# A change to a kernel

A Trainium2 kernel in raw Bass. Each change is traced through the code before it is run; then its result is given, and at the end why.

## The inputs

From the reference program:

~~~python
D_MODEL = 1024
BATCH = 1
SEQ = 128
DEPTH = 2
DEC_BATCH = 1
DEC_SEQ = 512
PAST_LEN = 128
GRID_W = 64
ROPE_THETA = 10000.0
NORM_EPS = 1e-6
Q_BLOCK = 128
NEG_INF = -1e30
DIFF_HEADS = 4
DIFF_QK_DIM = 64
DIFF_V_DIM = 2 * DIFF_QK_DIM
MLA_HEADS = 8
MLA_Q_RANK = 384
MLA_KV_RANK = 256
MLA_NOPE_DIM = 64
MLA_ROPE_DIM = 32
MLA_V_DIM = 64
AB_IN_SIZES = (DIFF_HEADS * 2 * DIFF_QK_DIM, DIFF_HEADS * 2 * DIFF_QK_DIM, DIFF_HEADS * DIFF_V_DIM,
               MLA_Q_RANK, MLA_KV_RANK, MLA_ROPE_DIM)
AB_IN = sum(AB_IN_SIZES)
AB_OUT = DIFF_HEADS * DIFF_V_DIM + MLA_HEADS * MLA_V_DIM
SWA_HEADS = 16
SWA_KV_HEADS = 4
SWA_GROUP = SWA_HEADS // SWA_KV_HEADS
SWA_HEAD_DIM = 64
WINDOW = 128
SWA_OUT = SWA_HEADS * SWA_HEAD_DIM
SWA_IN = SWA_OUT + 2 * SWA_KV_HEADS * SWA_HEAD_DIM
N_EXPERTS = 16
N_GROUPS = 4
EXPERTS_PER_GROUP = N_EXPERTS // N_GROUPS
TOP_K = 2
D_EXPERT = 256
N_AB_LAYERS = (DEPTH + 1) // 2
N_SWA_LAYERS = DEPTH // 2
F32 = jnp.float32
~~~

The reference program's inputs, by name, type and shape:

~~~text
x_prompt: float32 [1, 128, 1024]
x_sample: float32 [1, 512, 1024]
cache_diff_k: float32 [1, 1, 128, 4, 2, 64]
cache_diff_v: float32 [1, 1, 128, 4, 128]
cache_mla_ckv: float32 [1, 1, 128, 256]
cache_mla_krope: float32 [1, 1, 128, 32]
cache_swa_k: float32 [1, 1, 128, 4, 64]
cache_swa_v: float32 [1, 1, 128, 4, 64]
c: float32 [1, 1024]
c_ctx: float32 [1024]
ada_w: float32 [2, 1024, 6144]
ada_b: float32 [2, 6144]
norm1_g: float32 [2, 1024]
norm2_g: float32 [2, 1024]
final_norm_g: float32 [1024]
ab_w_in: float32 [1, 1024, 2208]
diff_lambda: float32 [1, 4, 64]
diff_subln_g: float32 [1, 128]
mla_q_norm_g: float32 [1, 384]
mla_w_qb: float32 [1, 384, 768]
mla_kv_norm_g: float32 [1, 256]
mla_w_kvb: float32 [1, 256, 1024]
ab_w_out: float32 [1, 1024, 1024]
swa_w_in: float32 [1, 1024, 1536]
swa_sink: float32 [1, 16]
swa_w_out: float32 [1, 1024, 1024]
router_w: float32 [1024, 16]
router_bias: float32 [16]
moe_w_gate: float32 [2, 16, 1024, 256]
moe_w_up: float32 [2, 16, 1024, 256]
moe_w_down: float32 [2, 16, 256, 1024]
~~~

## The kernel

This version passes the check below. Parts that the changes do not touch are left out, as marked.

~~~python
import math
from contextlib import ExitStack
import numpy as np
import concourse.bass as bass
from concourse import mybir
F32 = mybir.dt.float32
I32 = mybir.dt.int32
ALU = mybir.AluOpType
ACT = mybir.ActivationFunctionType
AX_X = mybir.AxisListType.X
P = 128
D = 1024
KC = D // P
MT = 5
PROMPT = 4
KT = 6
CACHE_KT, PROMPT_KT = 4, 5
# ... lines 18 to 22 left out
NG, EPG = 4, 4
# ... lines 24 to 28 left out
KB = 256
# ... lines 30 to 60 left out
def attention_units(l):
    heads = [("diff", h) for h in range(8)] + [("mla", h) for h in range(8)] if l == 0 else \
        [("swa", h) for h in range(16)]
    units = []
    for p in range(len(heads) // 2):
        for m in range(MT):
            for kind, h in heads[2 * p:2 * p + 2]:
                if m == PROMPT:
                    kts = [PROMPT_KT]
                elif kind == "swa":
# ... lines 71 to 73 left out
                units.append((kind, m, h, kts))
    return units
def pieces(kts):
    out = []
    for j, t in enumerate(kts):
# ... lines 79 to 83 left out
def build(nc, x_prompt, x_sample, cache_diff_k, cache_diff_v, cache_mla_ckv, cache_mla_krope, cache_swa_k,
# ... lines 85 to 88 left out
    with ExitStack() as ctx:
        def sb(name, shape, dt=F32):
            return ctx.enter_context(nc.sbuf_tensor(name, shape, dt))
        def sem(name):
            return ctx.enter_context(nc.semaphore(name))
        def per_layer(name):
            return [sem(f"{name}_l{l}") for l in range(2)]
        def scratch(name, shape, dt=F32):
            return nc.dram_tensor(name, shape, dt, kind="Internal").ap()
        class Repeated:
            def __init__(self, name, total):
                self.sem, self.total = sem(name), total
            def at(self, l, n):
                return l * self.total + n
        ps = ctx.enter_context(nc.psum_tensor("ps", [P, 8, 512], F32))
        X = sb("x_rows", [P, MT * D])
        H = sb("region_h", [P, 20 * KB])
        A = sb("region_a", [P, 80 * KB])
# ... lines 107 to 110 left out
        def view(region, at, *dims):
            v = region[:, at:at + int(np.prod(dims))]
            names = "abcd"[:len(dims)]
            if len(dims) > 1:
                v = v.rearrange(f"p ({' '.join(names)}) -> p {' '.join(names)}", **dict(zip(names[1:], dims[1:])))
            return v
# ... lines 117 to 123 left out
        w_in = view(A, 0, KC, AB_IN)
        qaT = view(A, KC * AB_IN, 4, MT * P)
        qbT = view(A, 0, MH, MT * P)
        kbT = view(A, 20 * KB, MH, NKEY)
        vb = view(A, 44 * KB, KT, 512)
        w_swa = view(A, 0, KC, SWA_IN)
        w_swao = view(A, 48 * KB, KC, D)
        ada_ring = [[view(R, i * 16 * KB, KC, 512) for i in range(3)] for R in (B, A)]
# ... lines 132 to 146 left out
        rmul = [view(ST, (2 + i) * P, P) for i in range(2)]
        arow = [view(ST, (4 + i) * P, P) for i in range(2)]
        acol = [view(ST, (6 + i) * P, 96) for i in range(2)]
        ada_out = [[view(A, KC * AB_IN + i * 512, 512) for i in range(2)], [view(ST, 8 * KB + i * 512, 512) for i in range(2)]]
        junk = view(ST, 4 * KB, D)
        qrow = view(ST, 0, 512)
        krow = view(ST, 2 * KB, 512)
        rtmp = view(ST, 4 * KB, 512)
        rtmp2 = view(ST, 6 * KB, 512)
        qlrow = view(ST, 8 * KB, QL)
        cvrow = view(ST, 8 * KB + QL, CKV + KR)
        qbrow = [view(ST, 0, 768), view(ST, 8 * KB, 768)]
        qsrow = view(ST, 0, D)
        ksrow = view(ST, 8 * KB, 4, 2, 64)
        prow = [view(ST, i * SW, SW) for i in range(3)]
        pT = [view(ST, 3 * SW + i * SW, MT, P) for i in range(2)]
        gate = [view(G, i * D, D) for i in range(2)]
        xn = [gate, [view(ST, 0, D), view(ST, 8 * KB, D)]]
        bc = [view(A, at * KB, 4, D) for at in (56, 0)]
        xg = [[view(A, at * KB + i * D, D) for i in range(2)] for at in (72, 16)]
        xgT = [[view(A, at * KB + i * D, KC, P) for i in range(2)] for at in (48, 24)]
        yr = [view(H, i * D, D) for i in range(2)]
        aT = [view(H, 8 * KB + i * 2 * P, 2 * P) for i in range(2)]
        ebuf = [view(H, 10 * KB + i * 2 * P, 2 * P) for i in range(2)]
        slot_lo = view(H, 0, 2 * MT, P)
        hit = view(H, 5 * KB, NT, E)
        slot_ge, slot_hi = view(H, 5 * KB + NT * E, 2 * MT, NT), view(H, 8 * KB, 2 * MT, NT)
        slotf, slotd, slotn = (view(H, 10 * KB + i * 2 * MT, 2 * MT) for i in range(3))
        rt = [12 * KB]
        def route_tmp(*dims):
            at = rt[0]
            rt[0] += int(np.prod(dims))
            assert rt[0] <= 20 * KB
            return view(H, at, *dims)
        sel, prod, o1, o2, mask = (route_tmp(MT, NG, EPG) for _ in range(5))
        pairs = route_tmp(MT * NG, 6)
        gs, goh, ing, ing2, oh1, oh2, eqt = (route_tmp(MT, 4) for _ in range(7))
        mx5 = route_tmp(MT)
        tot, cum, pref, slot = (route_tmp(MT, E) for _ in range(4))
        cnt, ntile, ends, starts = (route_tmp(E) for _ in range(4))
        thr_hit = route_tmp(E, MT)
        le_hit = route_tmp(E, E)
# ... lines 189 to 194 stand in the diff
        cex = sb("cond_exp", [P, 2, KC])
        csil = sb("cond_silu", [P, 2, KC])
        gcols = sb("gain_cols", [P, 4])
        rw = sb("router_w_sb", [P, KC, E])
        rbias = sb("router_bias_sb", [P, E])
        sink8 = sb("sink8", [P, 16])
        lam = sb("lam", [P, 8])
        ss = sb("sum_squares", [P, 16])
        var = sb("variance", [P, 16])
        rstd = sb("rstd", [P, 16])
        mhalf = sb("minus_half", [P, 16])
        nmx = sb("neg_max", [P, 4])
        mxs = sb("row_max", [P, 4])
        rsum = sb("row_sum", [P, 4])
        rrec = sb("row_rec", [P, 4])
        orow = sb("head_rows", [P, 2, P])
        osq = sb("head_squares", [P, P])
        scores = sb("scores", [P, MT, E])
        wsel = sb("wsel", [P, 4, MT])
        slots = sb("slots", [P, 2, MT], I32)
        eidf = sb("eid_f", [P, NT])
        eidi = sb("eid_i", [P, NT], I32)
        idall = sb("slot_ids", [P, NT], I32)
        idt = [sb(f"slot_ids_now{i}", [P, 1], I32) for i in range(2)]
        ada_rows = scratch("ada_rows", [2, 2, 6 * D])
        h2_dram = scratch("h2_rows", [MT * P, D])
        y_dram = scratch("expert_rows", [NT * P, D])
        ld_cst, ld_c, ld_x, ld_x2, ld_small, ld_mod = (sem(n) for n in ("ld_cst", "ld_c", "ld_x", "ld_x2", "ld_small", "ld_mod"))
        ld_ada = [sem(f"ld_ada{i}") for i in range(3)]
        ld_win, ld_lat, ld_cache, ld_vcache = (sem(n) for n in ("ld_win", "ld_lat", "ld_cache", "ld_vcache"))
# ... lines 225 to 240 stand in the diff
        ld_bc = Repeated("ld_bc", 64)
        s_ss = Repeated("s_ss", MT)
        s_var = Repeated("s_var", MT)
        s_rstd = Repeated("s_rstd", MT)
        s_xn = Repeated("s_xn", MT)
        s_n1t = Repeated("s_n1t", MT)
        s_n1a = Repeated("s_n1a", MT)
        s_n1d = Repeated("s_n1d", MT)
# ... lines 249 to 260 stand in the diff
        s_x = Repeated("s_mixT", UNITS // 2)
        s_xe = Repeated("s_mixed", UNITS // 2)
        s_op = Repeated("s_outproj", 2 * MT)
        s_oped = Repeated("s_outevac", 2 * MT)
        s_xup = Repeated("s_xup", MT)
        s_n2ss = Repeated("s_n2ss", MT)
        s_n2var = Repeated("s_n2var", MT)
        s_n2r = Repeated("s_n2r", MT)
        s_h2 = Repeated("s_h2", MT)
        s_n2t = Repeated("s_n2t", MT)
        s_n2a = Repeated("s_n2a", MT)
        s_n2d = Repeated("s_n2d", MT)
# ... lines 273 to 296 left out
        s_mt, s_gu, s_dn, s_xea, s_xed, s_ex, s_mc, s_act, s_yea, s_yed, s_idc, s_comb = (
            per_layer(n) for n in ("s_moeT", "s_gateup", "s_down", "s_xTa", "s_xTd", "s_moeexp", "s_moechain",
                                   "s_moeact", "s_yea", "s_yed", "s_idcopy", "s_combined"))
# ... lines 300 to 311 left out
        scale_of = {"diff": 64 ** -0.5, "mla": MQ ** -0.5, "swa": 64 ** -0.5}
# ... lines 313 to 319 left out
        def q_of(l, u):
            kind, m, h, _ = u
            half = slice((h % 2) * 64, (h % 2) * 64 + 64)
            if kind == "mla":
                return qbT[0:MQ, h, m * P:(m + 1) * P]
            return (qaT if kind == "diff" else qsT)[half, h // 2, m * P:(m + 1) * P]
        def k_of(l, u, kt, n):
            kind, m, h, _ = u
            half = slice((h % 2) * 64, (h % 2) * 64 + 64)
            cols = slice(kt * P, (kt + n) * P)
            if kind == "mla":
                return kbT[0:MQ, h, cols]
            return kaT[half, h // 2, cols] if kind == "diff" else ksT[half, h // 4, cols]
        def v_of(l, u, kt):
            kind, m, h, _ = u
            if kind == "diff":
                return vd[:, kt, (h // 2) * P:(h // 2 + 1) * P]
            return vb[:, kt, h * 64:(h + 1) * 64] if kind == "mla" else vs[:, kt, (h // 4) * 64:(h // 4 + 1) * 64]
        def score_row(u, w):
            return ps[:, 2 * (u % 3):2 * (u % 3) + 2, :].rearrange("p a b -> p (a b)")[:, 0:w]
        def probs_t(u, j):
            return ps[:, 6, j * P:(j + 1) * P] if j < 4 else ps[:, 2 * (u % 3) + 1, P:2 * P]
        def v_width(u):
            return P if u[0] == "diff" else 64
# ... lines 344 to 349 left out
        def _(sp):
            sp.dma_start(cin[:, 0, :], c_s.rearrange("a (p k) -> p (a k)", k=KC)).then_inc(ld_c, 16)
            sp.dma_start(cin[:, 1, :], c_ctx.rearrange("(p k) -> p k", k=KC)).then_inc(ld_c, 16)
            def ada_addends(l):
                for q in range(2):
                    sp.dma_start(radd[l][48 * q:48 * q + 48, :], ada_b[l].rearrange("(j p) -> j p", p=P)).then_inc(ld_mod, 16)
                    for j, n, g in ((0, 1, None), (1, 1, norm1_g), (2, 2, None), (4, 1, norm2_g), (5, 1, None)):
                        at = 48 * q + 8 * j
                        src = consts[0:8 * n, C_ONE:C_ONE + P] if g is None else g[l].rearrange("(j p) -> j p", p=P)
                        sp.dma_start(rmul[l][at:at + 8 * n, :], src).then_inc(ld_mod, 16)
            def ada_weights(l, first, end):
                for i in range(12 * l + first, 12 * l + end):
# ... lines 362 to 384 left out
            def load_rows(dst, l, j, s):
                for q in range(2):
                    sp.dma_start(dst[q], row_bc(ada_rows[l, q:q + 1, j * D:(j + 1) * D])).then_inc(s, 16)
            load_rows(gate, 0, 2, ld_gate.sem)
            sp.wait_ge(s_abrow, MT)
            sp.wait_ge(s_aba, 3 * MT)
            sp.wait_ge(s_abd, 2 * MT)
            sp.dma_start(new_diff_k.rearrange("a b s h t d -> s (a b h t d)"), krow).then_inc(s_about, 16)
            sp.dma_start(new_diff_v.rearrange("a b s h d -> s (a b h d)"), vd[:, PROMPT_KT, :]).then_inc(s_about, 16)
            sp.dma_start(new_mla_ckv.rearrange("a b s d -> s (a b d)"), cvrow[:, 0:CKV]).then_inc(s_about, 16)
            sp.dma_start(new_mla_krope.rearrange("a b s d -> s (a b d)"), cvrow[:, CKV:]).then_inc(s_about, 16)
            sp.wait_ge(s_kvp, 14)
# ... lines 397 to 403 stand in the diff
                if l == 0:
# ... lines 405 to 411 stand in the diff
                    sp.wait_ge(s_comb[0], MT)
                    sp.dma_start(w_swao, swa_w_out[0].rearrange(kp, p=P)).then_inc(ld_wout.sem, 16)
                    for t in range(2):
                        sp.dma_start(cache_k.rearrange("p (h t d) -> p h t d", t=2, d=64)[:, :, t, :],
                                     cache_swa_k.rearrange("a b s h d -> s (a b h) d")).then_inc(ld_scache, 16)
                    sp.dma_start(vs[:, CACHE_KT, :], cache_swa_v.rearrange("a b s h d -> s (a b h d)")).then_inc(ld_scache, 16)
                    sp.wait_ge(s_n1t.sem, s_n1t.at(1, MT))
                    sp.wait_ge(s_adast, 32)
                    load_rows(gate, 1, 2, ld_gate.sem)
                    sp.wait_ge(s_swrow, MT)
                    sp.dma_start(new_swa_k.rearrange("a b s h d -> s (a b h) d"), ksrow[:, :, 0, :]).then_inc(s_swout, 16)
                    sp.dma_start(new_swa_v.rearrange("a b s h d -> s (a b h d)"), vs[:, PROMPT_KT, :]).then_inc(s_swout, 16)
                    sp.wait_ge(s_swp, 3 * MT)
                    for w, j in enumerate((4, 3)):
# ... lines 426 to 482 left out
        def _(act):
            act.wait_ge(ld_c, 32)
            nc.scalar.activation(cex[:], cin[:], ACT.Exp, scale=-1.0).then_inc(s_cexp, 1)
            act.dma_start(sqj[:, 0:256], row_bc(diff_lambda.rearrange("l a d -> l (a d)"))).then_inc(ld_small, 16)
# ... lines 487 to 510 left out
            def ada_rows_out(l, first, end):
                for i in range(12 * l + first, 12 * l + end):
# ... lines 513 to 522 left out
            nc.scalar.activation(lam[:, 2:4], lam[:, 0:2], ACT.Exp).then_inc(s_lamx, 1)
# ... lines 524 to 531 left out
            def ab_transposed(m):
                act.wait_ge(s_abt, 4 * m + 2)
                kt = PROMPT_KT if m == PROMPT else m
                nc.scalar.activation(kaT[:, :, kt * P:(kt + 1) * P], ps[:, 1, :].rearrange("p (c t) -> p c t", c=4),
# ... lines 536 to 541 left out
            for m in range(MT):
# ... lines 543 to 546 left out
                nc.scalar.activation(sqj[:, 0:QL], ps[:, 4 + n % 4, 0:QL], ACT.Square, accum_out=ss[:, 8:9])\
# ... lines 548 to 550 left out
                nc.scalar.activation(sqj[:, 0:CKV], ps[:, 4 + (n + 1) % 4, 0:CKV], ACT.Square, accum_out=ss[:, 9:10])\
# ... lines 552 to 560 left out
                kt = PROMPT_KT if m == PROMPT else m
                nc.scalar.activation(vd[:, kt, :], ps[:, 4 + (n + 4) % 4, :], ACT.Copy).then_inc(s_aba, 1)
# ... lines 563 to 574 left out
                m, half = divmod(j, 2)
                if m >= 2 and half == 0:
                    act.wait_ge(s_qbt, 2 * (m - 1))
                act.wait_ge(s_qbp, j + 1)
                nc.scalar.activation(qbrow[m % 2][:, half * 384:(half + 1) * 384], ps[:, 4 + j % 4, 0:384], ACT.Copy)\
                    .then_inc(s_qba, 1)
                if half and m:
                    qb_transposed(m - 1)
            qb_transposed(MT - 1)
            for kt in range(KT):
                act.wait_ge(s_kvp, 2 * kt + 1)
                nc.scalar.activation(vb[:, kt, :], ps[:, 4 + (2 * kt) % 4, :], ACT.Copy).then_inc(s_kva, 1)
            def attention(l):
# ... lines 588 to 594 stand in the diff
                        act.wait_ge(s_x.sem, s_x.at(l, j + 1))
                        dst = hT[:, chunk, m * P:(m + 1) * P]
                        if kind == "diff":
                            ins = nc.scalar.activation(dst, ps[:, 7, P:2 * P], ACT.Copy, scale=lam[:, 5:6])
# ... lines 599 to 608 stand in the diff
                        kind, m, h, kts = U[i]
# ... lines 610 to 620 stand in the diff
                            .then_inc(s_p.sem, 1)
            def norm2(l):
                for m in range(MT + 3):
                    if m < MT:
                        act.wait_ge(s_xup.sem, s_xup.at(l, m + 1))
                        if m:
                            act.wait_ge(s_n2ss.sem, s_n2ss.at(l, m))
                        nc.scalar.activation(junk, x_rows[:, m, :], ACT.Square, accum_out=ss[:, m:m + 1])\
                            .then_inc(s_n2ss.sem, 1)
                    if 2 <= m <= MT + 1:
                        act.wait_ge(s_n2t.sem, s_n2t.at(l, m - 1))
                        nc.scalar.activation(xgT[l][m % 2][:, 0:4, :],
                                             ps[:, 4, :].rearrange("p (c t) -> p c t", c=4), ACT.Copy)\
# ... lines 634 to 638 left out
            def experts(l):
# ... lines 640 to 657 left out
                gathered(0, 1)
                with act.Fori(0, NP - 1) as i:
                    silu(i, 1)
                    gathered(i + 1, 0)
                    out_rows(i, 0)
                    silu(i + 1, 0)
                    gathered(i + 1, 1)
                    out_rows(i, 1)
                silu(NP - 1, 1)
                gathered(NP, 0)
                out_rows(NP - 1, 0)
                silu(NP, 0)
# ... lines 670 to 677 stand in the diff
            for m in range(MT + 2):
                if m < MT:
                    first_weighted(0, m)
                if 1 <= m <= MT:
                    act.wait_ge(s_comb[0], m)
                    square_sum(1, m - 1)
                if m >= 2:
                    norm1_evac(1, m - 2)
            def sw_transposed(m, kt):
                if kt != CACHE_KT:
                    act.wait_ge(s_swt, 3 * m + 1)
                    nc.scalar.activation(qsT[:, 0:4, m * P:(m + 1) * P], ps[:, 0, :].rearrange("p (c t) -> p c t", c=4),
                                         ACT.Copy).then_inc(s_swta, 1)
                    act.wait_ge(s_swt, 3 * m + 3)
                else:
                    act.wait_ge(s_swt, 3 * MT + 1)
                nc.scalar.activation(ksT[:, :, kt * P:(kt + 1) * P], ps[:, 2, :].rearrange("p (c t) -> p c t", c=4),
                                     ACT.Copy).then_inc(s_swta, 1)
            for m in range(MT):
                sw_transposed(m, PROMPT_KT if m == PROMPT else m)
            sw_transposed(MT, CACHE_KT)
# ... lines 699 to 706 stand in the diff
                if m < MT:
                    first_weighted(1, m)
                if m:
                    act.wait_ge(s_comb[1], m)
                    if m > 1:
                        act.wait_ge(s_fss, m - 1)
                    nc.scalar.activation(junk, x_rows[:, m - 1, :], ACT.Square, accum_out=ss[:, m - 1:m]).then_inc(s_fss, 1)
        @block.gpsimd
        def _(pool):
            nc.gpsimd.memset(mhalf[:], -0.5).then_inc(s_filled, 1)
            pool.wait_ge(s_filled, 1)
            def inverse_root(at, n, ready, value, done):
# ... lines 719 to 767 left out
        def _(dve):
            steps = [0]
            def link(*instructions):
                for ins in instructions:
                    ins.then_inc(chain_d, 1)
                    steps[0] += 1
                dve.wait_ge(chain_d, steps[0])
            tt = nc.vector.tensor_tensor
            ts = nc.vector.tensor_scalar
            dve.wait_ge(s_cexp, 1)
            link(ts(cex[:], cex[:], 1.0, None, ALU.add))
            link(nc.vector.reciprocal(cex[:], cex[:]))
            tt(csil[:], cin[:], cex[:], ALU.mult).then_inc(s_csil, 1)
            dve.wait_ge(ld_small, 9 * 16)
            l4 = sqj[:, 0:256].rearrange("p (a b d) -> p a b d", a=2, b=2)
            link(tt(sqj[:, 256:384].rearrange("p (a d) -> p a d", a=2), l4[:, :, 0, :], l4[:, :, 1, :], ALU.mult))
            nc.vector.tensor_reduce(lam[:, 0:2], sqj[:, 256:384].rearrange("p (a d) -> p a d", a=2), AX_X, ALU.add)\
                .then_inc(s_lamp, 1)
            dve.wait_ge(s_lamx, 1)
            link(tt(lam[:, 4:5], lam[:, 3:4], lam[:, 2:3], ALU.subtract))
            link(ts(lam[:, 4:5], lam[:, 4:5], -LAMBDA_INIT, None, ALU.add))
            link(ts(lam[:, 5:6], gcols[:, 3:4], 1.0 - LAMBDA_INIT, None, ALU.mult))
            link(ts(sink8[:], sink8[:], 8.0, None, ALU.mult))
            def variance(at, n, width, *, out):
                ts(var[:, at:at + n], ss[:, at:at + n], 1.0 / width, EPS, ALU.mult, ALU.add).then_inc(out, 1)
# ... lines 793 to 795 left out
            def ada(l):
# ... lines 797 to 801 left out
                link(nc.vector.scalar_tensor_tensor(out=arow[l][0:96, :], in0=ps[0:96, 2 + l, 0:P],
                                                    scalar=cst[0:96, C_SCL:C_SCL + 1], in1=radd[l][0:96, :],
                                                    op0=ALU.add, op1=ALU.add))
# ... lines 805 to 807 left out
            def normed(l, m):
# ... lines 809 to 811 left out
                ts(xn[l][m % 2], x_rows[:, m, :], rstd[:, m:m + 1], None, ALU.mult).then_inc(s_xn.sem, 1)
            def norm1_evac(l, m):
                dve.wait_ge(s_n1t.sem, s_n1t.at(l, m + 1))
                for k in range(4, KC):
                    ins = ts(hT[:, k, m * P:(m + 1) * P], ps[:, (m % 2) * 2 + 1, (k - 4) * P:(k - 3) * P],
                             acolumn(l, m, 1, k), acolumn(l, m, 0, k), ALU.mult, ALU.add)
# ... lines 818 to 825 left out
            def rope(dst, src, m, dim, heads, done=None):
# ... lines 827 to 835 left out
                return tt(dst, t, t2, ALU.add)
# ... lines 837 to 840 left out
            def latents_transposed(kt, n):
                dve.wait_ge(s_abt, n)
                nc.vector.tensor_copy(ckvT[:, :, kt * P:(kt + 1) * P], ps[:, 3, 0:2 * P].rearrange("p (c t) -> p c t", c=2))
                nc.vector.tensor_copy(krT[0:KR, kt * P:(kt + 1) * P], ps[0:KR, 3, 2 * P:3 * P]).then_inc(s_abtd, 2 if n % 4 == 0 else 1)
            for m in range(MT):
                n = 5 * m
                dve.wait_ge(s_abss, 2 * m + 2)
                ts(var[:, 8:9], ss[:, 8:9], 1.0 / QL, EPS, ALU.mult, ALU.add)
                ts(var[:, 9:10], ss[:, 9:10], 1.0 / CKV, EPS, ALU.mult, ALU.add).then_inc(s_abvar, 1)
# ... lines 850 to 885 left out
                    dve.sem_inc(s_qbr, 1)
                if m:
                    qb_transposed(m - 1)
            qb_transposed(MT - 1)
            for i in range(8):
                n = 2 * i + 1 if i < 6 else 6 + i
                p, piece = divmod(i, 2)
                cols = slice(0, 512) if piece == 0 else slice(512, NKEY)
                w = 512 if piece == 0 else NKEY - 512
                dve.wait_ge(s_kvp, n + 1)
                nc.vector.tensor_copy(kbT[0:64, 2 * p, cols], ps[0:64, 4 + n % 4, 0:w])
                nc.vector.tensor_copy(kbT[0:64, 2 * p + 1, cols], ps[64:128, 4 + n % 4, 0:w]).then_inc(s_kvd, 1)
# ... lines 898 to 938 stand in the diff
                        dve.wait_ge(s_s.sem, s_s.at(l, i + 1))
                        sc = score_row(i, SW)
                        if kind == "swa":
                            todo = []
                            if m != PROMPT:
                                for j, kt in enumerate(kts[:-1]):
                                    if kt != m:
                                        s = sc[:, j * P:(j + 1) * P]
                                        todo.append(tt(s, s, masks[kt - m], ALU.add))
                            todo.append(nc.vector.tensor_copy(sc[:, w:w + 1], sink8[:, h:h + 1]))
                            link(*todo)
                            w += 1
                        link(nc.vector.tensor_reduce(mxs[:, i % 4:i % 4 + 1], sc[:, 0:w], AX_X, ALU.max))
                        ts(nmx[:, i % 4:i % 4 + 1], mxs[:, i % 4:i % 4 + 1], -scale_of[kind], None, ALU.mult)\
                            .then_inc(s_nm.sem, 1)
                    if i >= 5 and i % 2 and U[i - 5][0] == "diff":
                        j = (i - 5) // 2
# ... lines 956 to 967 stand in the diff
                    dve.wait_ge(ld_x2, 32)
                dve.wait_ge(ld_bc.sem, ld_bc.at(l, 64))
                for m in range(MT + 2):
                    if m < MT:
                        for half in range(2):
                            j = 2 * m + half
                            cols = slice(half * 512, half * 512 + 512)
                            dve.wait_ge(s_op.sem, s_op.at(l, j + 1))
                            t = (prow_a, prow_b)[half]
                            tt(t, ps[:, j % 4, :], gate[cond(m)][:, cols], ALU.mult).then_inc(s_oped.sem, 1)
                            dve.wait_ge(s_oped.sem, s_oped.at(l, j + 1))
                            ins = tt(x_rows[:, m, cols], x_rows[:, m, cols], t, ALU.add)
                        ins.then_inc(s_xup.sem, 1)
                    if 1 <= m <= MT:
# ... lines 982 to 991 left out
                        tt(h2, h2, bc[l][:, 2 + cond(u), :], ALU.add).then_inc(s_h2.sem, 1)
# ... lines 993 to 1005 left out
            def route(l):
                sc4 = scores[:].rearrange("p m (g e) -> p m g e", g=NG)
                dve.wait_ge(s_rx.sem, s_rx.at(l, MT))
                link(ts(scores[:], scores[:], 1.0, None, ALU.add))
                link(nc.vector.reciprocal(scores[:], scores[:]))
                link(tt(sel.rearrange("p m g e -> p m (g e)"), scores[:], rbias[:].unsqueeze(1).broadcast_to([P, MT, E]), ALU.add))
                s20 = sel.rearrange("p m g e -> p (m g) e")
                link(tt(pairs[:, :, 0:3], s20[:, :, 0:3], s20[:, :, 1:4], ALU.add),
                     tt(pairs[:, :, 3:5], s20[:, :, 0:2], s20[:, :, 2:4], ALU.add),
                     tt(pairs[:, :, 5:6], s20[:, :, 0:1], s20[:, :, 3:4], ALU.add))
                link(nc.vector.tensor_reduce(gs.rearrange("p m g -> p (m g)"), pairs, AX_X, ALU.max))
                first_of(gs, goh)
                link(tt(prod, sel, goh.unsqueeze(3).broadcast_to([P, MT, NG, EPG]), ALU.mult))
                link(nc.vector.tensor_reduce(ing, prod.rearrange("p m g e -> p m e g"), AX_X, ALU.add))
                first_of(ing, oh1)
                link(nc.vector.scalar_tensor_tensor(out=ing2, in0=oh1, scalar=NEG, in1=ing, op0=ALU.mult, op1=ALU.add))
# ... lines 1022 to 1025 left out
                tt(mask, o1, o2, ALU.add).then_inc(s_mask.sem, 1)
                for w, o in ((0, o1), (1, o2)):
                    link(tt(prod, sc4, o, ALU.mult))
                    link(nc.vector.tensor_reduce(wsel[:, w, :], prod.rearrange("p m g e -> p m (g e)"), AX_X, ALU.add))
                link(tt(wsel[:, 2, :], wsel[:, 0, :], wsel[:, 1, :], ALU.add))
                link(nc.vector.reciprocal(wsel[:, 3, :], wsel[:, 2, :]))
# ... lines 1032 to 1038 left out
                for m in range(1, MT):
                    link(tt(pref[:, m, :], pref[:, m - 1, :], tot[:, m - 1, :], ALU.add))
                link(tt(cnt, pref[:, MT - 1, :], tot[:, MT - 1, :], ALU.add))
                link(tt(cum, cum, pref, ALU.add))
                link(tt(thr_hit, cnt.unsqueeze(2).broadcast_to([P, E, MT]),
                        cst[:, C_THR:C_THR + 80].rearrange("p (e k) -> p e k", e=E), ALU.is_gt))
                link(nc.vector.tensor_reduce(ntile, thr_hit, AX_X, ALU.add))
                link(tt(le_hit, ntile.unsqueeze(1).broadcast_to([P, E, E]),
                        cst[:, C_LE:C_LE + E * E].rearrange("p (e k) -> p e k", e=E), ALU.mult))
                link(nc.vector.tensor_reduce(ends, le_hit, AX_X, ALU.add))
                link(tt(hit, ends.unsqueeze(1).broadcast_to([P, NT, E]),
                        cst[:, C_IOTA:C_IOTA + NT * E].rearrange("p (t e) -> p t e", e=E), ALU.is_le))
                link(nc.vector.tensor_reduce(eidf[:], hit, AX_X, ALU.add))
                link(ts(eidf[:], eidf[:], float(E - 1), None, ALU.min))
                nc.vector.tensor_copy(eidi[:], eidf[:]).then_inc(s_slots.sem, 1)
                link(tt(starts, ends, ntile, ALU.subtract))
                link(ts(starts, starts, float(P), None, ALU.mult))
                link(tt(slot, cum, starts.unsqueeze(1).broadcast_to([P, MT, E]), ALU.add))
                for w, o in ((0, o1), (1, o2)):
                    link(tt(prod.rearrange("p m g e -> p m (g e)"), slot, o.rearrange("p m g e -> p m (g e)"), ALU.mult))
                    link(nc.vector.tensor_reduce(slotf[:, w * MT:(w + 1) * MT], prod.rearrange("p m g e -> p m (g e)"),
                                                 AX_X, ALU.add))
                link(nc.vector.tensor_copy(slots[:].rearrange("p w m -> p (w m)"), slotf),
                     ts(slotd, slotf, 1.0 / P, None, ALU.mult))
                tiles = cst[:, C_IOTA:C_IOTA + NT * E:E].unsqueeze(1).broadcast_to([P, 2 * MT, NT])
                link(tt(slot_ge, slotd.unsqueeze(2).broadcast_to([P, 2 * MT, NT]), tiles, ALU.is_ge))
                link(nc.vector.tensor_reduce(slotn, slot_ge, AX_X, ALU.add),
                     tt(slot_hi[:, :, 0:NT - 1], slot_ge[:, :, 0:NT - 1], slot_ge[:, :, 1:NT], ALU.subtract),
                     nc.vector.tensor_copy(slot_hi[:, :, NT - 1:NT], slot_ge[:, :, NT - 1:NT]))
                link(nc.vector.scalar_tensor_tensor(out=slotn, in0=slotn, scalar=-float(P), in1=slotf, op0=ALU.mult, op1=ALU.add))
# ... lines 1069 to 1075 left out
            def experts(l):
# ... lines 1077 to 1081 left out
                def silu(i, b):
                    t = 2 * i + b
                    dve.wait_ge(s_ex[l], t + 1)
                    ts(ebuf[b], ebuf[b], 1.0, None, ALU.add).then_inc(s_mc[l], 1)
                    dve.wait_ge(s_mc[l], 3 * t + 1)
                    nc.vector.reciprocal(ebuf[b], ebuf[b]).then_inc(s_mc[l], 1)
# ... lines 1088 to 1112 left out
            def combine(l, m):
                a, b = yc[2 * m], yc[2 * m + 1]
                dve.wait_ge(s_ya.sem, s_ya.at(l, m + 1))
                link(nc.vector.scalar_tensor_tensor(out=a, in0=b, scalar=wsel[:, 1, m:m + 1], in1=a,
                                                    op0=ALU.mult, op1=ALU.add))
                link(tt(a, a, gate[cond(m)], ALU.mult))
                tt(x_rows[:, m, :], x_rows[:, m, :], a, ALU.add).then_inc(s_comb[l], 1)
# ... lines 1120 to 1142 left out
            for m in range(MT):
                for o in range(3):
# ... lines 1145 to 1160 left out
                    kt = PROMPT_KT if m == PROMPT else m
# ... lines 1162 to 1166 left out
                    link(nc.vector.tensor_copy(vs[:, kt, :], src[:, 256:512]),
# ... lines 1168 to 1189 left out
        def _(pe):
            mm = nc.tensor.matmul
            pe.wait_ge(s_csil, 1)
            pe.wait_ge(ld_cst, 16)
            def ada(l, first, end):
                for n in range(first, end):
                    i = 12 * l + n
                    if n < 12:
# ... lines 1198 to 1200 left out
                        for k in range(KC):
                            ins = mm(ps[0:2, 4 + i % 2, :], csil[:, :, k], ada_ring[l][i % 3][:, k, :],
# ... lines 1203 to 1241 left out
            def ab_transposes(m, q, k, ql, cv):
# ... lines 1243 to 1245 left out
                for bank, row, n in ((0, q, 4), (1, k, 4), (2, ql, 3)):
                    if row is None:
# ... lines 1248 to 1257 left out
            for m in range(MT):
                for o, grp in enumerate(AB_ORDER):
# ... lines 1260 to 1262 left out
                    for k in range(KC):
                        ins = mm(ps[:, 4 + n % 4, 0:w], hT[:, k, m * P:(m + 1) * P], w_in[:, k, at:at + w],
# ... lines 1265 to 1287 left out
            for m in range(MT + 1):
                if m < MT:
                    for half in range(2):
# ... lines 1291 to 1293 left out
                        for k in range(3):
                            ins = mm(ps[:, 4 + j % 4, 0:384], qlT[:, k, m * P:(m + 1) * P],
# ... lines 1296 to 1300 left out
            for n in range(14):
# ... lines 1302 to 1308 left out
                for k in range(2):
                    if is_v:
                        kt = n // 2
                        ins = mm(ps[:, 4 + n % 4, :], ckvT[:, k, kt * P:(kt + 1) * P], wkvb[:, k, 512:1024],
                                 start=(k == 0), stop=(k == 1))
                    else:
                        p, piece = divmod(n // 2 if n < 12 else n - 6, 2)
                        cols = slice(0, 512) if piece == 0 else slice(512, NKEY)
                        w = 512 if piece == 0 else NKEY - 512
                        ins = mm(ps[:, 4 + n % 4, 0:w], wkvb[:, k, p * P:(p + 1) * P], ckvT[:, k, cols],
                                 start=(k == 0), stop=(k == 1))
                ins.then_inc(s_kvp, 1)
            pe.wait_ge(s_kva, 6)
            pe.wait_ge(s_kvd, 8)
            pe.wait_ge(s_krc, 8)
            pe.wait_ge(s_qbta, MT)
            pe.wait_ge(s_qbtd, MT)
            pe.wait_ge(ld_vcache, 16)
            pe.wait_ge(s_about, 64)
# ... lines 1328 to 1345 stand in the diff
                    if i < n:
# ... lines 1347 to 1377 stand in the diff
                for m in range(MT + 3):
                    if m < MT:
                        for half in range(2):
                            j = 2 * m + half
                            if j >= 4:
                                pe.wait_ge(s_oped.sem, s_oped.at(l, j - 3))
                            for k in range(KC):
                                ins = mm(ps[:, j % 4, :], hT[:, k, m * P:(m + 1) * P],
                                         w_out[:, k, half * 512:(half + 1) * 512], start=(k == 0), stop=(k == KC - 1))
                            ins.then_inc(s_op.sem, 1)
                    if 2 <= m <= MT + 1:
                        u = m - 2
# ... lines 1390 to 1397 left out
                    if m >= 3:
# ... lines 1399 to 1403 left out
                        for k in range(KC):
                            ins = mm(ps[:, 6, 0:E], xgT[l][u % 2][:, k, :], rw[:, k, :], start=(k == 0), stop=(k == KC - 1))
# ... lines 1406 to 1408 left out
                mm(ps[:, 7, 0:80], tri, m80, start=True, stop=True)
                mm(ps[:, 7, 80:160], ones, m80, start=True, stop=True).then_inc(s_cnt.sem, 1)
# ... lines 1411 to 1413 left out
                for j in range(2 * MT):
                    ins = mm(ps[:, 3, 0:NT], slot_lo[:, j, :], slot_hi[:, j, :], start=(j == 0), stop=(j == 2 * MT - 1))
# ... lines 1416 to 1421 left out
            def experts(l):
# ... lines 1423 to 1432 left out
                def gate_up(i, b):
# ... lines 1434 to 1437 left out
                    for q, w in enumerate((wg[b], wg[b], wu[b], wu[b])):
                        for k in range(KC):
                            ins = mm(ps[:, 2 + b, q * P:(q + 1) * P], w[:, k, (q % 2) * P:(q % 2 + 1) * P],
                                     xgT[l][b][:, k, :], start=(k == 0), stop=(k == KC - 1))
                    ins.then_inc(s_gu[l], 1)
                def down(i, b):
# ... lines 1444 to 1448 left out
                    for half in range(2):
                        for q in range(2):
                            ins = mm(ps[:, 4 + 2 * b + half, :], aT[b][:, q * P:(q + 1) * P],
# ... lines 1452 to 1473 left out
            def sw_transposes(m, q, k):
# ... lines 1475 to 1477 left out
                if q is not None:
# ... lines 1479 to 1487 left out
            for m in range(MT):
                for o in range(3):
# ... lines 1490 to 1492 left out
                    for k in range(KC):
                        ins = mm(ps[:, 4 + n % 4, :], hT[:, k, m * P:(m + 1) * P], w_swa[:, k, o * 512:(o + 1) * 512],
# ... lines 1495 to 1515 left out
def kernel(**inputs):
# ... lines 1517 to 1522 left out
    for name in _INS + ['consts']:
        a = constants() if name == 'consts' else _np.ascontiguousarray(inputs[name])
        arrays[f"in_{name}_dram"] = a
        args.append(nc.dram_tensor(f"in_{name}_dram", a.shape, _mybir.dt.from_np(a.dtype), kind="ExternalInput").ap())
    for i, (shape, dtype) in enumerate(_OUTS):
        dt = _mybir.dt.from_np(_np.dtype(dtype))
        args.append(nc.dram_tensor(f"out_{i}_dram", shape, dt, kind="ExternalOutput").ap())
# ... lines 1530 to 1532 left out
~~~

## The check

Each version is built for the chip and then run in the instruction-level simulator with its race detector on. The run must end, and the outputs must be finite and agree with the reference within bounds. A version can fail by a data race, a semaphore race, a deadlock, NaN or inf, wrong values, a read of memory that it has not written, or a refusal by the build. The simulator fills memory that was never written with NaN and refuses most reads of bytes that still belong to an earlier tile. The race detector takes semaphore waits and drains, with what follows from them, as order. Queue order serves between TensorE's matmuls and transposes, except in the row-tile case below; on another engine it does not order a compute instruction's write after an earlier compute instruction's read, whatever the distance. It also counts as data races, when nothing orders them, two engines on one PSUM bank and 32-partition quadrant, reads included; two matmuls from different row tiles of one tiling mode into one bank and quadrant; and two Pool instructions in which different Q7 cores both read or both write the same 16 partitions, the cores being counted from each operand's start partition. A wait on an engine's compute instruction covers its earlier compute instructions. Most reads of SBUF or PSUM bytes last written under another tensor's name are refused, padding included.

## Change 1, to the kernel above

~~~diff
--- before.py
+++ after.py
@@ -189,6 +189,7 @@
         cache_k = sb("cache_k_rows", [P, 512])
         cache_c = view(ST, 8 * KB + QL + CKV + KR, CKV + KR)
         sqj = sb("square_out", [P, 384])
+        first_half = sqj[:, 0:P]
         ckv_g = sb("ckv_g", [P, CKV])
         ada_cols = [sb(f"ada_cols{l}", [P, 96]) for l in range(2)]
         cin = sb("cond_in", [P, 2, KC])
@@ -225,16 +226,12 @@
         units = [attention_units(l) for l in range(2)]
         UNITS = len(units[0])
         assert UNITS == len(units[1])
-        blocks = [[(u, u + 2, u + 3, u + 5 if u % 2 else None)
-                   for u, (kind, *_) in enumerate(units[l]) if kind != "diff" or u % 2] for l in range(2)]
-        def blocks_of(l, n):
-            return sum(b[0] < n for b in blocks[l])
-        def block_of(l, u):
-            return [b[0] for b in blocks[l]].index(u)
         def wide(l, n):
-            return sum(len(units[l][b[0]][3]) == 5 for b in blocks[l][:n])
-        def due(l, i, what):
-            return [(n, b[0]) for n, b in enumerate(blocks[l]) if b[what] == i]
+            return sum(len(u[3]) == 5 for u in units[l][:n])
+        T_AFTER, V_AFTER, X_AFTER = 2, 3, 5
+        def due(i, after):
+            u = i - after
+            return [u] if 0 <= u < UNITS and (after != X_AFTER or u % 2) else []
         ld_wout = Repeated("ld_wout", 16)
         ld_gate = Repeated("ld_gate", 32)
         ld_gate2 = Repeated("ld_gate2", 32)
@@ -249,12 +246,11 @@
         s_s = Repeated("s_scores", UNITS)
         s_nm = Repeated("s_negmax", UNITS)
         s_p = Repeated("s_probs", UNITS)
-        s_cmb = sem("s_combined")
-        s_t = Repeated("s_probsT", len(blocks[0]))
-        s_ta = Repeated("s_pTa", len(blocks[0]))
-        s_td = Repeated("s_pTd", wide(0, len(blocks[0])))
-        s_o = Repeated("s_pv", len(blocks[0]))
-        s_oe = Repeated("s_oevac", len(blocks[0]))
+        s_t = Repeated("s_probsT", UNITS)
+        s_ta = Repeated("s_pTa", UNITS)
+        s_td = Repeated("s_pTd", wide(0, UNITS))
+        s_o = Repeated("s_pv", UNITS)
+        s_oe = Repeated("s_oevac", UNITS)
         s_or = Repeated("s_orow", UNITS // 2)
         s_ovar = Repeated("s_ovar", 4 * MT)
         s_orstd = Repeated("s_orstd", 4 * MT)
@@ -397,7 +393,7 @@
             sp.wait_ge(s_krc, 8)
             sp.dma_start(w_abo, ab_w_out[0].rearrange(kp, p=P)).then_inc(ld_wout.sem, 16)
             sp.wait_ge(s_about, 64)
-            sp.wait_ge(s_o.sem, s_o.at(0, 4 * MT))
+            sp.wait_ge(s_o.sem, s_o.at(0, 8 * MT))
             sp.dma_start(x_rows[:, 0:4, :], x_sample.rearrange("a (m p) d -> p (a m) d", p=P)).then_inc(ld_x2, 16)
             sp.dma_start(x_rows[:, 4, :], x_prompt.rearrange("a p d -> p (a d)")).then_inc(ld_x2, 16)
             for l in range(2):
@@ -405,7 +401,7 @@
                     for w, j in enumerate((4, 3)):
                         load_rows([bc[0][:, 2 * w, :], bc[0][:, 2 * w + 1, :]], 0, j, ld_bc.sem)
                     sp.wait_ge(s_s.sem, s_s.at(0, len(units[0])))
-                    sp.wait_ge(s_o.sem, s_o.at(0, len(blocks[0])))
+                    sp.wait_ge(s_o.sem, s_o.at(0, UNITS))
                     ada_weights(1, 0, 3)
                     ada_addends(1)
                 else:
@@ -588,7 +584,7 @@
                 U = units[l]
                 n = len(U)
                 for i in range(n + 5):
-                    for _, u in due(l, i, 3):
+                    for u in due(i, X_AFTER):
                         j = u // 2
                         kind, m, h, _ = U[2 * j]
                         chunk = h // 2 + (4 if kind == "mla" else 0)
@@ -599,10 +595,10 @@
                         else:
                             ins = nc.scalar.activation(dst, ps[:, 7, P:2 * P], ACT.Copy)
                         ins.then_inc(s_xe.sem, 1)
-                    for b, u in due(l, i, 1):
+                    for u in due(i, T_AFTER):
                         w = min(len(U[u][3]), 4)
-                        act.wait_ge(s_t.sem, s_t.at(l, b + 1))
-                        nc.scalar.activation(pT[b % 2][:, 0:w, :],
+                        act.wait_ge(s_t.sem, s_t.at(l, u + 1))
+                        nc.scalar.activation(pT[u % 2][:, 0:w, :],
                                              ps[:, 6, 0:w * P].rearrange("p (c t) -> p c t", c=w), ACT.Copy)\
                             .then_inc(s_ta.sem, 1)
                     if i < n:
@@ -610,11 +606,7 @@
                         w = len(kts) * P + (kind == "swa")
                         act.wait_ge(s_nm.sem, s_nm.at(l, i + 1))
                         if i >= 3:
-                            u = i - 3
-                            if U[u][0] == "diff" and u % 2 == 0:
-                                act.wait_ge(s_cmb, u // 2 + 1)
-                            else:
-                                act.wait_ge(s_t.sem, s_t.at(l, block_of(l, u) + 1))
+                            act.wait_ge(s_t.sem, s_t.at(l, i - 2))
                         sc = score_row(i, w)
                         nc.scalar.activation(prow[i % 3][:, 0:w], sc, ACT.Exp, bias=nmx[:, i % 4:i % 4 + 1],
                                              scale=scale_of[kind], accum_out=rsum[:, i % 4:i % 4 + 1])\
@@ -670,8 +662,8 @@
                 out_rows(NP - 1, 1)
                 out_rows(NP, 0)
             attention(0)
-            act.wait_ge(s_t.sem, s_t.at(0, len(blocks[0])))
-            act.wait_ge(s_o.sem, s_o.at(0, len(blocks[0])))
+            act.wait_ge(s_t.sem, s_t.at(0, UNITS))
+            act.wait_ge(s_o.sem, s_o.at(0, UNITS))
             norm2(0)
             ada_rows_out(1, 0, 12)
             experts(0)
@@ -699,8 +691,8 @@
             act.wait_ge(s_swout, 32)
             act.wait_ge(s_swt, 3 * MT + 1)
             attention(1)
-            act.wait_ge(s_t.sem, s_t.at(1, len(blocks[1])))
-            act.wait_ge(s_o.sem, s_o.at(1, len(blocks[1])))
+            act.wait_ge(s_t.sem, s_t.at(1, UNITS))
+            act.wait_ge(s_o.sem, s_o.at(1, UNITS))
             norm2(1)
             experts(1)
             for m in range(MT + 1):
@@ -898,41 +890,35 @@
             def attention(l):
                 U = units[l]
                 n = len(U)
-                def rows_out(b, u):
+                def rows_out(u):
                     kind, m, h, _ = U[u]
                     j = u // 2
                     col = slice(u % 4, u % 4 + 1)
-                    dve.wait_ge(s_o.sem, s_o.at(l, b + 1))
-                    if j >= 2 and (kind == "diff" or u % 2 == 0):
+                    dve.wait_ge(s_o.sem, s_o.at(l, u + 1))
+                    if j >= 2 and u % 2 == 0:
                         dve.wait_ge(s_x.sem, s_x.at(l, j - 1))
-                    if kind == "diff":
-                        ts(orow[:, j % 2, :], ps[:, 7, 0:P], rrec[:, (u - 1) % 4:(u - 1) % 4 + 1], None, ALU.mult)\
-                            .then_inc(s_oe.sem, 1)
-                        dve.wait_ge(s_oe.sem, s_oe.at(l, b + 1))
+                    link(nc.vector.reciprocal(rrec[:, col], rsum[:, col]))
+                    if kind == "diff" and u % 2 == 0:
+                        ts(first_half, ps[:, 7, 0:P], rrec[:, col], None, ALU.mult).then_inc(s_oe.sem, 1)
+                    elif kind == "diff":
+                        link(ts(rrec[:, col], rrec[:, col], lam[:, 4:5], None, ALU.mult))
+                        dve.wait_ge(s_oe.sem, s_oe.at(l, u))
+                        nc.vector.scalar_tensor_tensor(out=orow[:, j % 2, :], in0=ps[:, 7, 0:P], scalar=rrec[:, col],
+                                                       in1=first_half, op0=ALU.mult, op1=ALU.add).then_inc(s_oe.sem, 1)
+                        dve.wait_ge(s_oe.sem, s_oe.at(l, u + 1))
                         link(nc.vector.tensor_tensor_reduce(out=osq[:], in0=orow[:, j % 2, :], in1=orow[:, j % 2, :],
                                                             scale=1.0, scalar=0.0, op0=ALU.mult, op1=ALU.add,
                                                             accum_out=ss[:, 12 + j % 2:13 + j % 2]))
                         variance(12 + j % 2, 1, P, out=s_ovar.sem)
                     else:
-                        link(nc.vector.reciprocal(rrec[:, col], rsum[:, col]))
                         half = slice((u % 2) * 64, (u % 2) * 64 + 64)
                         ts(orow[:, j % 2, half], ps[:, 7, 0:64], rrec[:, col], None, ALU.mult).then_inc(s_oe.sem, 1)
                         if u % 2:
-                            dve.wait_ge(s_oe.sem, s_oe.at(l, b + 1))
+                            dve.wait_ge(s_oe.sem, s_oe.at(l, u + 1))
                             if l or j:
                                 dve.wait_ge(s_or.sem, s_or.at(l, j))
                             dve.sem_inc(s_or.sem, 1)
                 for i in range(n + 3):
-                    if 0 < i < n and i % 2 == 0 and U[i - 1][0] == "diff":
-                        w = len(U[i - 1][3]) * P
-                        first, second = (slice(u % 4, u % 4 + 1) for u in (i - 2, i - 1))
-                        dve.wait_ge(s_p.sem, s_p.at(l, i))
-                        link(nc.vector.reciprocal(rrec[:, first], rsum[:, first]),
-                             nc.vector.reciprocal(rrec[:, second], rsum[:, second]))
-                        link(nc.vector.scalar_tensor_tensor(out=rrec[:, second], in0=rsum[:, first], scalar=lam[:, 4:5],
-                                                            in1=rrec[:, second], op0=ALU.mult, op1=ALU.mult))
-                        nc.vector.scalar_tensor_tensor(out=prow[(i - 1) % 3][:, 0:w], in0=prow[(i - 1) % 3][:, 0:w],
-                                                       scalar=rrec[:, second], in1=prow[(i - 2) % 3][:, 0:w], op0=ALU.mult, op1=ALU.add).then_inc(s_cmb, 1)
                     if i < n:
                         kind, m, h, kts = U[i]
                         w = len(kts) * P
@@ -956,12 +942,12 @@
                         dve.wait_ge(s_orstd.sem, s_orstd.at(l, j + 1))
                         ts(orow[:, j % 2, :], orow[:, j % 2, :], rstd[:, 12 + j % 2:13 + j % 2], None, ALU.mult)\
                             .then_inc(s_or.sem, 1)
-                    for b, u in due(l, i, 1):
+                    for u in due(i, T_AFTER):
                         if len(U[u][3]) == 5:
-                            dve.wait_ge(s_t.sem, s_t.at(l, b + 1))
-                            nc.vector.tensor_copy(pT[b % 2][:, 4, :], probs_t(u, 4)).then_inc(s_td.sem, 1)
-                    for b, u in due(l, i, 2):
-                        rows_out(b, u)
+                            dve.wait_ge(s_t.sem, s_t.at(l, u + 1))
+                            nc.vector.tensor_copy(pT[u % 2][:, 4, :], probs_t(u, 4)).then_inc(s_td.sem, 1)
+                    for u in due(i, V_AFTER):
+                        rows_out(u)
             def out_and_norm2(l):
                 dve.wait_ge(ld_gate.sem, ld_gate.at(l, 32))
                 if l == 0:
@@ -1328,18 +1314,18 @@
             def attention(l):
                 U = units[l]
                 n = len(U)
-                def times_values(b, u):
-                    pe.wait_ge(s_ta.sem, s_ta.at(l, b + 1))
-                    if wide(l, b + 1):
-                        pe.wait_ge(s_td.sem, s_td.at(l, wide(l, b + 1)))
-                    if b:
-                        pe.wait_ge(s_oe.sem, s_oe.at(l, b))
-                    pairs = sum(x[3] is not None and x[3] <= u + 3 for x in blocks[l])
-                    if pairs:
+                def times_values(u):
+                    pe.wait_ge(s_ta.sem, s_ta.at(l, u + 1))
+                    if wide(l, u + 1):
+                        pe.wait_ge(s_td.sem, s_td.at(l, wide(l, u + 1)))
+                    if u:
+                        pe.wait_ge(s_oe.sem, s_oe.at(l, u))
+                    pairs = (u + V_AFTER - X_AFTER + 1) // 2
+                    if pairs > 0:
                         pe.wait_ge(s_xe.sem, s_xe.at(l, pairs))
                     kts = U[u][3]
                     for j, kt in enumerate(kts):
-                        ins = mm(ps[:, 7, 0:v_width(U[u])], pT[b % 2][:, j, :], v_of(l, U[u], kt),
+                        ins = mm(ps[:, 7, 0:v_width(U[u])], pT[u % 2][:, j, :], v_of(l, U[u], kt),
                                  start=(j == 0), stop=(j == len(kts) - 1))
                     ins.then_inc(s_o.sem, 1)
                 for i in range(n + 5):
@@ -1347,31 +1333,28 @@
                         u = U[i]
                         if i >= 3:
                             pe.wait_ge(s_p.sem, s_p.at(l, i - 2))
-                            if wide(l, blocks_of(l, i - 2)):
-                                pe.wait_ge(s_td.sem, s_td.at(l, wide(l, blocks_of(l, i - 2))))
+                            if wide(l, i - 2):
+                                pe.wait_ge(s_td.sem, s_td.at(l, wide(l, i - 2)))
                         for col, kt, w in pieces(u[3]):
                             ins = mm(score_row(i, SW)[:, col:col + w * P], q_of(l, u),
                                      k_of(l, u, kt, w), start=True, stop=True)
                         ins.then_inc(s_s.sem, 1)
-                    for _, u in due(l, i, 3):
+                    for u in due(i, X_AFTER):
                         j = u // 2
                         pe.wait_ge(s_or.sem, s_or.at(l, j + 1))
-                        pe.wait_ge(s_oe.sem, s_oe.at(l, sum(x[2] < i for x in blocks[l])))
+                        pe.wait_ge(s_oe.sem, s_oe.at(l, min(i - V_AFTER, UNITS)))
                         if j:
                             pe.wait_ge(s_xe.sem, s_xe.at(l, j))
                         nc.tensor.transpose(ps[:, 7, P:2 * P], orow[:, j % 2, :], ident).then_inc(s_x.sem, 1)
-                    for b, u in due(l, i, 1):
-                        if U[u][0] == "diff":
-                            pe.wait_ge(s_cmb, u // 2 + 1)
-                        else:
-                            pe.wait_ge(s_p.sem, s_p.at(l, u + 1))
-                        if b:
-                            pe.wait_ge(s_ta.sem, s_ta.at(l, b))
+                    for u in due(i, T_AFTER):
+                        pe.wait_ge(s_p.sem, s_p.at(l, u + 1))
+                        if u:
+                            pe.wait_ge(s_ta.sem, s_ta.at(l, u))
                         for j in range(len(U[u][3])):
                             ins = nc.tensor.transpose(probs_t(u, j), prow[u % 3][:, j * P:(j + 1) * P], ident)
                         ins.then_inc(s_t.sem, 1)
-                    for b, u in due(l, i, 2):
-                        times_values(b, u)
+                    for u in due(i, V_AFTER):
+                        times_values(u)
             def out_and_router(l, w_out):
                 pe.wait_ge(s_xe.sem, s_xe.at(l, len(units[l]) // 2))
                 pe.wait_ge(ld_wout.sem, ld_wout.at(l, 16))
~~~

### Trace

1. The hunks in order.
 - `first_half = sqj[:, 0:P]`: a view of `square_out`.
 - `blocks`, `blocks_of` and `block_of` go; `wide(l, n)` now counts units; `due(i, after)` uses distances 2, 3, 5.
 - `s_cmb` goes; `s_t`, `s_ta`, `s_o`, `s_oe` total UNITS, `s_td` totals `wide(0, UNITS)`.
 - SP waits for `s_o` at 8*MT, then at UNITS.
 - ACT: X evacuation, `pT[u % 2]` copy, and exp waiting on `s_t` at i-2; tail waits at UNITS.
 - DVE: `rows_out(u)` per unit with `first_half`, `rrec`, `rsum`, `orow`; the combining block on `prow` goes; column-4 copies per unit.
 - PE: `times_values(u)` on bank 7, score waits, X transposes, probability transposes on bank 6.

2. Unit counts. Layer 0 has 16 heads, 8 pairs, MT = 5, so UNITS = 80. Diff pairs give units 0 to 39, even then odd head on the same m; mla gives 40 to 79. The non-prompt layer-0 units appear to have 5 key tiles, making `s_td` total 64. The lines choosing the swa key tiles are left out, but `wide` counts both layers with the same function that guards copies and waits. `due(i, X_AFTER)` yields odd u only, so 40 pairs, matching `s_x` and `s_xe` at UNITS//2.

3. Arithmetic. Formerly P2 was scaled by lam4*rsum1/rsum2, added to P1, multiplied by V and divided by rsum1. Now even u gives O1/rsum1 in `first_half`; odd u gives O2*(lam4/rsum2) + `first_half`. That is the same expression, and both heads take V from `h // 2`. Both feed `osq` and the variance only once, on odd u, so `s_ovar` still totals 20.

4. Who else owns `sqj[:, 0:128]`? ACT writes it with `Square` at each m, and DVE waits `s_abss, 2 * m + 2`; at m=4 that is 10, covering the last Square. The earlier DVE product reading `l4` is inside `link`. First access in attention is the write at u=0, before the read at u=1, under the name `square_out`. Norm squares later go to `junk`. No other printed use overlaps once attention has started.

5. `first_half` across trips. u=0: the `ts` raises `s_oe` to 1. u=1: `dve.wait_ge(s_oe.sem, s_oe.at(l, u))` is 1, so the read is ordered; then the wait for 2 follows. u=2 writes again after that wait. Last pair: u=38 writes, u=39 waits 39, then 40. The Trainium skill's vector page says a pipeline DRAIN does not make a same-engine read-after-write safe; here semaphores supply the order.

6. `rrec[:, u % 4]`. The reciprocal is linked, the in-place multiply by `lam[:, 4:5]` is linked, then it serves as scalar. Could the reciprocal at u+4 overtake the scalar read at u? Even u is covered by the odd unit's `s_oe` wait, odd u by its own `u + 1` wait; mla and swa odd units also wait `u + 1`. Ordered.

7. `rsum[:, u % 4]` is now read later, at DVE trip u+3. Is it overwritten by exp(u+4)? That exp waits `s_nm` at u+5, which DVE raises in trip u+4, after the linked reciprocal of trip u+3. For u=0: exp(4) waits for 5, issued in trip 4. The read sees exp(u): `s_o` u+1 comes from PE, which waited `s_p` u+1 before transposing. Both directions hold.

8. `prow[i % 3]`. exp(3) overwrites `prow[0]`, having waited `s_t` at 1, which is the transposes of unit 0. exp(79) waits 77, unit 76. The DVE reader and writer of `prow` are gone with `s_cmb`, so no second consumer remains. PE's `s_p` u+1 wait replaces the combined wait.

9. Score banks. Unit 3 writes banks 0 and 1 after `s_p` 1 and `s_td` at `wide(l, 1)` = 1, so both exp(0) and the DVE read of `probs_t(0, 4)` in bank 1 are finished. Middle unit 43 waits `s_p` 41 and copies for units 0 to 40. The column-4 transpose of u lands in bank 2*(u%3)+1 after exp(u); no other engine holds that bank then.

10. Bank 6 and `pT`. Transposes of u wait `s_ta` at u, so ACT's read of bank 6 is over. ACT writes `pT[u % 2]` after `s_t` u+1; PE's values product of u-2 is in trip u+1 and the transposes in trip u+2, so that wait covers the earlier product. DVE's column 4 has the same protection. The product waits both `s_ta` u+1 and `s_td` at `wide(l, u+1)`.

11. Bank 7. Does X meet a DVE read? At trip i, products issued are units 0 to i-4, that is i-3, and the wait is `min(i - V_AFTER, UNITS)`: trip 6 gives 3, trip 84 gives 80. Does a product meet ACT's X read? Product u in trip u+3 follows X pairs with odd index up to u-2, count (u-1)//2. The formula gives 0 at u=1, 1 at u=3, 39 at u=79; u=0 gives -1 and is guarded. The skill's PSUM page makes any two engines on one bank and quadrant a collision, so these waits matter; DVE reads only after `s_o`, which follows the `s_xe` wait.

12. `orow` and small columns. Even u with j>=2 waits `s_x` j-1, the transpose of pair j-2, before either unit writes. At j=20 it waits 19, pair 18, the same `orow[:, 0]`. The skipped wait at odd u is covered by the even one. `var`, `rstd` and `ss` columns 12 and 13 of pair j-2 were consumed before that transpose, through `s_ovar`, `s_orstd` and `s_or`. The pool body is left out, but its count of 20 is unchanged.

13. Changeover on `s_or`. Pair 19 normalises in trip 43. Pair 20's `sem_inc` is in trip 44 after waiting for 20. No mixed increment meets a wait.

14. Deadlock. PE trip i needs DVE trip i-1 at the latest: for `s_oe` and `s_td`, and for `s_or` of the pair due at i. DVE trip i needs PE trip i for `s_s`, `s_t`, `s_o`, and `s_x` j-1 from PE trip 2j+2 while it stands in trip 2j+3. ACT exp(i) needs `s_t` from PE trip i-1. The X evacuation opens ACT trip i and needs PE's X, before that trip's T. Every edge points backwards or follows PE's order; trips 80 to 82 on DVE drain units 77 to 79.

15. SP. `s_o` at 40 means units 0 to 39 finished their products, so diff operands are dead before `x_rows` is loaded. The UNITS waits cover the rest, and `s_o.at(1, ...)` starts at 80.

16. Operand legality. `scalar_tensor_tensor` has one PSUM tensor input, bank 7, one SBUF input and fp32 [P,1] scalars, all from partition 0. The skill allows one PSUM tensor input. No space is added.

17. Weighing: no fault found. The riskiest new access is the delayed `rsum` read against exp(u+4), closed by `act.wait_ge(s_nm.sem, s_nm.at(l, i + 1))` behind the linked reciprocal; next is `first_half`, closed by the `s_oe` waits. The forecast is a pass, with residual doubt on left-out uses of `sqj`.

Verdict before the run: it passes the check (chance of passing: 94 in 100).

### Result

The version passed the check.

## Why change 1 passed

A near version failed with a data race:

~~~text
RaceCondition: Single-core race (core 0)
WRITE(region_a) without proper synchronization with prior op READ(region_a) which is DVE instruction #457, but this WRITE is only synchronized with DVE instructions through #451. The current op is SDMA packets on HWDGE queue of SP (qSPDynamicHW) engines 0,1,2,3,4,5,6,7,8,9,10,11,12,13,14,15 (#45 on engine 0).
[cut]
~~~

From that version to this one:

~~~diff
--- before.py
+++ after.py
@@ -160,5 +160,4 @@
         ksrow = view(ST, 8 * KB, 4, 2, 64)
         prow = [view(ST, i * SW, SW) for i in range(3)]
-        first_half = view(A, 56 * KB, P)
         pT = [view(ST, 3 * SW + i * SW, MT, P) for i in range(2)]
         gate = [view(G, i * D, D) for i in range(2)]
@@ -191,4 +190,5 @@
         cache_c = view(ST, 8 * KB + QL + CKV + KR, CKV + KR)
         sqj = sb("square_out", [P, 384])
+        first_half = sqj[:, 0:P]
         ckv_g = sb("ckv_g", [P, CKV])
         ada_cols = [sb(f"ada_cols{l}", [P, 96]) for l in range(2)]
~~~

The riskiest point is the storage of `first_half`. DVE writes it after an even diff unit's product and reads it after the odd unit's. Here it is `sqj[:, 0:P]`, and no printed DMA writes `sqj` once attention has started. The earlier ACT squares are closed by `dve.wait_ge(s_abss, 2 * m + 2)`, which reaches 10 at m = 4. Between DVE's own accesses, the `s_oe` waits at u and u + 1 give the order.

The near version put the buffer at `view(A, 56 * KB, P)`, the first columns of `bc[0]`. SP fills `bc[0]` by `load_rows` after `sp.wait_ge(s_o.sem, s_o.at(0, 8 * MT))`. Count 40 says PE has finished product 39. That product waited for `s_oe` at 39, so the wait covers DVE through unit 38's write. Unit 39's `scalar_tensor_tensor` reads `first_half` only after `s_o` reaches 40, so the load can overwrite it. This is the READ, DVE #457, with coverage ending at #451: the message names `region_a` and not the view, but only the place of `first_half` differs between the two versions. Counting DVE compute instructions only, and a column-4 copy for unit 40, that read is the sixth after unit 38's `ts`, which fits 451 and 457.

The deciding rule, from the check's text and the message, is that a DMA write needs a wait covering an earlier compute reader on another engine than the one that issues it. A PE count does not cover the DVE read that follows it. The move to `sqj` takes that reader out of the region SP reloads.

On a chip. No chip run of this version is shown, and a pass in the simulator leaves that open.

The trace in hindsight. The forecast was right. Step 4 decided it by following the other writers of `sqj`, and step 5 ordered the two DVE accesses. Recounted: `s_abss` 10, `s_oe` 39 then 40, 40 pairs, X waits 3 and 80, pair 19 in trip 43. Step 4 rested partly on left-out lines, since the layer-1 `square_sum` body is not printed; step 2's five key tiles and step 12's pool body did too. The pass settles for the checker the doubt about left-out uses of `sqj`. Step 15 took `s_o` at 40 only as the death of PE's operands. It did not mention that unit 39's DVE read is still outstanding there, which is harmless only because of where `first_half` lies.

To carry over. When a change adds a temporary that DVE reads after a PE product, check every DMA that reloads its bytes: a wait on the product's count covers the PE reads, not the DVE read that follows.
